# Preparing the padding columns of the scratch tile used for the block-transposed token sums of the first residual's first part

A Trainium2 kernel in raw Bass, reviewed for correctness before it was run.

## The reference

~~~python
import math
import jax, jax.numpy as jnp
from jax import lax
import numpy as np
D_MODEL = 1024
BATCH = 1
SEQ = 256
DEPTH = 2
N_MIXERS = 2
N_META = 16
RMS_EPS = 1e-6
RET_HEADS = 4
RET_QK_DIM = D_MODEL // RET_HEADS
RET_V_DIM = 2 * D_MODEL // RET_HEADS
RET_CHUNK = 128
ROPE_BASE = 10000.0
LRU_WIDTH = D_MODEL
LRU_BLOCKS = 4
LRU_BLOCK_W = LRU_WIDTH // LRU_BLOCKS
LRU_C = 8.0
LRU_CONV_W = 4
LRU_CONV_LEFT = 2
FFN_HIDDEN = 3 * D_MODEL
FFN_CONV_W = 3
FFN_CONV_LEFT = 1
N_RET = (DEPTH + 1) // 2
N_LRU = DEPTH // 2
kernel_name = "hybrid_retention_rglru_convffn_encoder"
def rmsnorm(x, g):
    xf = x.astype(jnp.float32)
    y = xf * lax.rsqrt(jnp.mean(xf * xf, axis=-1, keepdims=True) + RMS_EPS)
    return (y * g.astype(jnp.float32)).astype(x.dtype)
def dwconv(x, w, b, left):
    K, C = w.shape
    y = lax.conv_general_dilated(
        x, w.astype(x.dtype)[:, None, :], window_strides=(1,),
        padding=[(left, K - 1 - left)], dimension_numbers=("NWC", "WIO", "NWC"),
        feature_group_count=C)
    return y + b.astype(x.dtype)
def rotary(x, pos):
    d = x.shape[-1]
    inv = ROPE_BASE ** (-jnp.arange(0, d, 2, dtype=jnp.float32) / d)
    ang = pos[:, None] * inv[None, :]
    cos = jnp.cos(ang)[None, :, None, :]
    sin = jnp.sin(ang)[None, :, None, :]
    x1, x2 = x[..., : d // 2], x[..., d // 2:]
    return jnp.concatenate([x1 * cos - x2 * sin, x2 * cos + x1 * sin], axis=-1)
def retention_one_direction(q, k, v, log_gamma, include_diag):
    B, H, Tp, dk = q.shape
    dv = v.shape[-1]
    C = RET_CHUNK
    N = Tp // C
    idx = jnp.arange(C, dtype=jnp.float32)
    diff = idx[:, None] - idx[None, :]
    mask = diff >= 0 if include_diag else diff > 0
    lg = log_gamma[:, None, None]
    intra_decay = jnp.where(mask[None], jnp.exp(lg * jnp.maximum(diff, 0.0)[None]), 0.0)
    q_decay = jnp.exp(log_gamma[:, None] * (idx + 1.0)[None])[..., None]
    k_decay = jnp.exp(log_gamma[:, None] * (C - 1.0 - idx)[None])[..., None]
    chunk_decay = jnp.exp(log_gamma * C)[:, None, None]
    def to_chunks(t):
        return t.reshape(B, H, N, C, t.shape[-1]).transpose(2, 0, 1, 3, 4)
    def body(R, inp):
        qc, kc, vc = inp
        s = jnp.einsum("bhid,bhjd->bhij", qc, kc) * intra_decay
        o = jnp.einsum("bhij,bhje->bhie", s, vc) + jnp.einsum("bhid,bhde->bhie", qc, R) * q_decay
        R = chunk_decay * R + jnp.einsum("bhjd,bhje->bhde", kc * k_decay, vc)
        return R, o
    R0 = jnp.zeros((B, H, dk, dv), jnp.float32)
    _, o = lax.scan(body, R0, (to_chunks(q), to_chunks(k), to_chunks(v)))
    return o.transpose(1, 2, 0, 3, 4).reshape(B, H, Tp, dv)
def retention_mixer(h, w_in, w_out, pos):
    B, T, _ = h.shape
    proj = h @ w_in
    q, k, v, g = jnp.split(proj, [D_MODEL, 2 * D_MODEL, 4 * D_MODEL], axis=-1)
    q = rotary(q.astype(jnp.float32).reshape(B, T, RET_HEADS, RET_QK_DIM), pos)
    k = rotary(k.astype(jnp.float32).reshape(B, T, RET_HEADS, RET_QK_DIM), pos) * (RET_QK_DIM ** -0.5)
    v = v.astype(jnp.float32).reshape(B, T, RET_HEADS, RET_V_DIM)
    pad = (-T) % RET_CHUNK
    def prep(t):
        return jnp.pad(t.transpose(0, 2, 1, 3), ((0, 0), (0, 0), (pad, 0), (0, 0)))
    q, k, v = prep(q), prep(k), prep(v)
    log_gamma = jnp.log1p(-jnp.exp2(-5.0 - jnp.arange(RET_HEADS, dtype=jnp.float32)))
    fwd = retention_one_direction(q, k, v, log_gamma, True)
    flip = lambda t: jnp.flip(t, axis=2)
    bwd = flip(retention_one_direction(flip(q), flip(k), flip(v), log_gamma, False))
    o = (fwd + bwd)[:, :, pad:].transpose(0, 2, 1, 3)
    mu = jnp.mean(o, axis=-1, keepdims=True)
    var = jnp.var(o, axis=-1, keepdims=True)
    o = ((o - mu) * lax.rsqrt(var + RMS_EPS)).reshape(B, T, RET_HEADS * RET_V_DIM)
    y = jax.nn.silu(g.astype(jnp.float32)) * o
    return y.astype(h.dtype) @ w_out
def rglru_one_direction(x, w_a, b_a, w_i, b_i, lam, reverse):
    B, T, R = x.shape
    xb = x.reshape(B, T, LRU_BLOCKS, LRU_BLOCK_W)
    ga = jnp.einsum("btnd,nde->btne", xb, w_a.astype(jnp.float32)).reshape(B, T, R) + b_a.astype(jnp.float32)
    gi = jnp.einsum("btnd,nde->btne", xb, w_i.astype(jnp.float32)).reshape(B, T, R) + b_i.astype(jnp.float32)
    r = jax.nn.sigmoid(ga)
    i = jax.nn.sigmoid(gi)
    log_a = -LRU_C * r * jax.nn.softplus(-lam.astype(jnp.float32))
    a = jnp.exp(log_a)
    u = jnp.sqrt(-jnp.expm1(2.0 * log_a)) * (i * x)
    def combine(e1, e2):
        a1, b1 = e1
        a2, b2 = e2
        return a1 * a2, a2 * b1 + b2
    _, hs = lax.associative_scan(combine, (a, u), reverse=reverse, axis=1)
    return hs
def rglru_mixer(h, w_in, conv_w, conv_b, w_a, b_a, w_i, b_i, lam, w_out):
    proj = h @ w_in
    gate, xr = jnp.split(proj, 2, axis=-1)
    xr = dwconv(xr, conv_w, conv_b, LRU_CONV_LEFT).astype(jnp.float32)
    y = (rglru_one_direction(xr, w_a[0], b_a[0], w_i[0], b_i[0], lam[0], False)
         + rglru_one_direction(xr, w_a[1], b_a[1], w_i[1], b_i[1], lam[1], True))
    y = y * jax.nn.gelu(gate.astype(jnp.float32), approximate=True)
    return y.astype(h.dtype) @ w_out
def conv_ffn(h, w_in, conv_w, conv_b, w_out):
    u = dwconv(h @ w_in, conv_w, conv_b, FFN_CONV_LEFT)
    val, gate = jnp.split(u, 2, axis=-1)
    return (jax.nn.gelu(gate, approximate=True) * val) @ w_out
def setup_inputs(seed: int = 0) -> dict:
    key = jax.random.key(seed)
    ks = jax.random.split(key, 20)
    D, R, F, NB, bw = D_MODEL, LRU_WIDTH, FFN_HIDDEN, LRU_BLOCKS, LRU_BLOCK_W
    nrm = jax.random.normal
    a0 = jax.random.uniform(ks[12], (N_LRU, 2, R), jnp.float32, 0.9, 0.999)
    p = a0 ** (1.0 / LRU_C)
    lam = jnp.log(p) - jnp.log1p(-p)
    return {
        "x": nrm(ks[0], (BATCH, SEQ, D), jnp.float32),
        "meta_tokens": nrm(ks[1], (N_META, D), jnp.float32),
        "norm_gains": 1.0 + 0.05 * nrm(ks[2], (DEPTH, 4, D), jnp.float32),
        "ret_w_in": nrm(ks[3], (N_RET, D, 6 * D), jnp.float32) * D ** -0.5,
        "ret_w_out": nrm(ks[4], (N_RET, 2 * D, D), jnp.float32) * (2 * D) ** -0.5,
        "lru_w_in": nrm(ks[5], (N_LRU, D, 2 * R), jnp.float32) * D ** -0.5,
        "lru_conv_w": nrm(ks[6], (N_LRU, LRU_CONV_W, R), jnp.float32) * LRU_CONV_W ** -0.5,
        "lru_conv_b": 0.01 * nrm(ks[7], (N_LRU, R), jnp.float32),
        "lru_w_a": nrm(ks[8], (N_LRU, 2, NB, bw, bw), jnp.float32) * bw ** -0.5,
        "lru_b_a": 0.01 * nrm(ks[9], (N_LRU, 2, R), jnp.float32),
        "lru_w_i": nrm(ks[10], (N_LRU, 2, NB, bw, bw), jnp.float32) * bw ** -0.5,
        "lru_b_i": 0.01 * nrm(ks[11], (N_LRU, 2, R), jnp.float32),
        "lru_lambda": lam,
        "lru_w_out": nrm(ks[13], (N_LRU, R, D), jnp.float32) * R ** -0.5,
        "ffn_w_in": nrm(ks[14], (DEPTH, D, 2 * F), jnp.float32) * D ** -0.5,
        "ffn_conv_w": nrm(ks[15], (DEPTH, FFN_CONV_W, 2 * F), jnp.float32) * FFN_CONV_W ** -0.5,
        "ffn_conv_b": 0.01 * nrm(ks[16], (DEPTH, 2 * F), jnp.float32),
        "ffn_w_out": nrm(ks[17], (DEPTH, F, D), jnp.float32) * F ** -0.5,
    }
def reference(x, meta_tokens, norm_gains, ret_w_in, ret_w_out, lru_w_in, lru_conv_w,
              lru_conv_b, lru_w_a, lru_b_a, lru_w_i, lru_b_i, lru_lambda, lru_w_out,
              ffn_w_in, ffn_conv_w, ffn_conv_b, ffn_w_out):
    B = x.shape[0]
    meta = jnp.broadcast_to(meta_tokens.astype(x.dtype)[None], (B, N_META, D_MODEL))
    h = jnp.concatenate([meta, x], axis=1)
    pos = jnp.arange(h.shape[1], dtype=jnp.float32)
    for i in range(DEPTH):
        g = norm_gains[i]
        j = i // N_MIXERS
        a = rmsnorm(h, g[0])
        if i % N_MIXERS == 0:
            m = retention_mixer(a, ret_w_in[j], ret_w_out[j], pos)
        else:
            m = rglru_mixer(a, lru_w_in[j], lru_conv_w[j], lru_conv_b[j], lru_w_a[j],
                            lru_b_a[j], lru_w_i[j], lru_b_i[j], lru_lambda[j], lru_w_out[j])
        h = h + rmsnorm(m, g[1])
        f = conv_ffn(rmsnorm(h, g[2]), ffn_w_in[i], ffn_conv_w[i], ffn_conv_b[i], ffn_w_out[i])
        h = h + rmsnorm(f, g[3])
    return h[:, N_META:]
_drawn_inputs = setup_inputs
def setup_inputs(seed=0):
    import zlib
    import numpy as np
    out = dict(_drawn_inputs(seed))
    spreads = {}
    factors = {'lru_b_a': 45.412, 'lru_b_i': 27.139, 'ffn_conv_b': 3.056}
    for name, (base, spread) in spreads.items():
        noise = np.random.default_rng([zlib.crc32(name.encode()), seed]).standard_normal(out[name].shape)
        drawn = base * np.exp(spread * noise) if base else spread * noise
        out[name] = __import__('jax').numpy.asarray(drawn.astype(out[name].dtype))
    for name, factor in factors.items():
        out[name] = (out[name] * factor).astype(out[name].dtype)
    return out
~~~

## The kernel before

This version read memory that it had not written, or went out of bounds:

~~~text
RuntimeError: Attempt to read data for sbuf tensor rs0 (id: 27) accessed memory that's partially uninitialized
~~~

Parts that the change does not touch are left out, as marked.

~~~python
from contextlib import ExitStack
import concourse.bass as bass
from concourse import mybir
import numpy as np
F32 = mybir.dt.float32
F16 = mybir.dt.float16
ALU = mybir.AluOpType
ACTF = mybir.ActivationFunctionType
AX_X = mybir.AxisListType.X
P = 128
BANK = 512
EPS = 1e-6
W_SCALE = 2.0 ** 6
A_SCALE = 2.0 ** 4
UNSCALE = 1.0 / (W_SCALE * A_SCALE)
D = 1024
SEQ = 256
META = 16
T = SEQ + META
DT = D // P
HEADS = 4
FFN = 3 * D
FT = FFN // P
LRU_TAPS, LRU_LEFT = 4, 2
LRU_BLOCKS = 4
EDGE = 32
TOK_TILES = [(0, P), (P, P), (T - EDGE, EDGE)]
KEY_TILES = [slice(0, P), slice(P, 2 * P)]
NTT = len(TOK_TILES)
HEAD_V = 2 * D // HEADS
DECAY_W = 2 * P + T
BLOCK = 32
TURNED = (0, 1, 3)
TOK_BLOCKS = -(-T // BLOCK)
PART_BLOCKS = -(-(T - 96) // BLOCK)
KC = 8
CW = 512
SUB = 4
RET_IN = [3 * h for h in range(HEADS)]
RET_OUT = 3 * HEADS
FFN_CHUNKS = 2 * FFN // CW
FFN_OUT_K = FFN // (KC * P)
# ... lines 43 to 49 left out
CHUNKS = FFN1_OUT + 2 * FFN_OUT_K
PE_ORDER = (list(range(FFN0_OUT)) + FFN0_OUT_AT + [XR0, XR1, GT0, GT1, LRU_OUT, LRU_OUT + 1]
            + list(range(FFN1_IN, CHUNKS)))
RANK = {c: n for n, c in enumerate(PE_ORDER)}
RING = [c for c in PE_ORDER if c not in (FFN0_IN, XR0, XR1, GT0, LRU_OUT + 1, FFN1_IN + 1)]
RING_RANK = {c: n for n, c in enumerate(RING)}
# ... lines 56 to 61 left out
JOIN_ORDER = (2, 3, 0, 1, 4, 5, 6, 7)
SPLIT = T - 96
NORM_BASE = (0, DT, 3 * DT, 5 * DT)
PARTS = (slice(0, SPLIT), slice(SPLIT, T))
STAGGERED = (RET_OUT + 3, ffn_out(0, 2 * FFN_OUT_K - 1), GT1)
def freed(c, q):
    return used(before(c), SUB - 1 if before(c) in STAGGERED else q)
RET_OUT_ORDER = [(0, 0), (0, 1), (1, 0), (1, 1)]
_order = ([("pre", 0)] + [("head", h) for h in range(HEADS)] + [("post", 0, 0), ("post", 0, 1), ("pre", 1)]
          + [("post", 1, 0), ("post", 1, 1), ("pre", 2), ("post", 2), ("pre", 3)])
ESTIMATE = {which: n + 1 for n, which in enumerate(_order)}
MEAN = {which: n + 1 for n, which in enumerate(w for w in _order if w[0] != "head")}
Y_FFN = [HEADS, HEADS + FFN_CHUNKS + 4]
Y_LRU = HEADS + FFN_CHUNKS
LRU_PARS = 88
TOKEN_LOADS = [(0, 1), (1, 1), (2, 2), (4, 2), (6, 2)]
HALF = KC // 2 * CW
FIRST_ROWS = [(k, 1) for k in range(KC - 2)] + [(KC - 2, 2)]
TOKEN_LOAD_OF = [n for n, (_, count) in enumerate(TOKEN_LOADS) for _ in range(count)]
# ... lines 81 to 84 left out
def build(nc, tokens, gains, lru_pars, ffn_pars, chunks, ident, rope, decay, out):
    ctx = ExitStack()
    with ctx:
        def sb(name, shape, dt=F32):
            return ctx.enter_context(nc.sbuf_tensor(name, shape, dt))
        def sem(name):
            return ctx.enter_context(nc.semaphore(name))
# ... lines 92 to 111 left out
        est_warm = sb("est_warm", [P, 1])
        rs0 = sb("rs0", [P, T])
        rs1 = sb("rs1", [P, T])
        roots = sb("roots", [P, T + TOK_BLOCKS * BLOCK])
        rs = roots[:, T:]
        rs_in = roots[:, 0:T]
        sq_sum = sb("sq_sum", [P, T])
        tok_part = rs1[:, BLOCK:BLOCK + TOK_BLOCKS]
        cpar = sb("cpar", [P, 2, FFN_CHUNKS, 16])
        fin_s = sb("fin_s", [P, 8, 2])
# ... lines 122 to 157 left out
        R_HI, R_LO, R_KEY = 32, 64, 96
# ... lines 159 to 199 left out
        ps = ctx.enter_context(nc.psum_tensor("ps", [P, 8, BANK], F32))
        X, Y = 0, 4
        GATE_SET = [X, Y, X, Y, Y, X, Y, X]
        STAT = X
        STAT_IN = [X + 3, X + 3, Y + 3, Y + 3]
        HEAD_BANKS = [(X, Y), (Y, X), (X, Y), (Y, X)]
        FULL = [X, Y]
        PART_BANK = [(Y, X), (X, Y)]
        FFN_BANKS = [(Y, X), (X, Y)]
# ... lines 209 to 212 left out
        LAST = X + 2
        LAST_PARTS = (slice(0, 3 * BANK // 4), slice(3 * BANK // 4, BANK))
        def gain(norm, dt):
            return gains_sb[:, norm * DT + dt:norm * DT + dt + 1]
        LC, LB, LBA, LBI, LL = 0, 32, 40, 56, 72
# ... lines 218 to 409 left out
        def _(act):
# ... lines 411 to 425 left out
            def estimate(bank, t0, up, n_up, n, times=1.0):
                act.wait_ge(up, n_up)
                if n > 1:
                    act.wait_ge(rs_made, n - 1)
                act.activation(rs0[:, t0:T], ps[:, bank, t0:T], ACTF.Abs_reciprocal_sqrt, scale=times,
                               bias=eps_sb[:, 0:1]).then_inc(rs_est, 1)
            def estimate_blocks(bank, up, n_up, n, size, at=0, blocks=TOK_BLOCKS):
                act.wait_ge(up, n_up)
                if n > 1:
                    act.wait_ge(rs_made, n - 1)
                act.activation(rs0[:, 0:blocks], ps[:, bank, at:at + blocks], ACTF.Abs_reciprocal_sqrt,
                               scale=1.0 / size, bias=eps_sb[:, 0:1]).then_inc(rs_est, 1)
            def load_estimate_table():
# ... lines 439 to 471 left out
            def estimate_part(i, part):
                n = ESTIMATE[("post", i, part)]
                act.wait_ge(ms_up, MEAN[("post", i, part)])
                act.wait_ge(rs_made, n - 1)
                act.activation(rs0[:, PARTS[part]], part_mean(i, part, PARTS[part]), ACTF.Abs_reciprocal_sqrt,
                               bias=eps_sb[:, 0:1]).then_inc(rs_est, 1)
            def estimate_input(i, t0):
# ... lines 479 to 511 left out
            def join_first(c):
# ... lines 513 to 516 left out
                estimate_blocks(PART_BANK[0][0], ms_up, MEAN[("post", 0, 0)], ESTIMATE[("post", 0, 0)], D, BANK // 2,
                                PART_BLOCKS)
                prep(FFN0_IN + 1, 0)
                prep(FFN0_IN + 1, 1)
# ... lines 521 to 841 left out
                        if (n, q) not in ((0, 0), (0, 1)):
                            prep(c + 2, q)
                if n == 2 * FFN_OUT_K - 2:
                    load_estimate_table()
                if n == FFN_OUT_K:
                    for tt in range(2):
                        act.wait_ge(w_used, used(FFN1_OUT + FFN_OUT_K - 1))
                        fin_square(X + tt, slice(0, BANK), fin_s[:, 0, tt:tt + 1], tt)
            act.wait_ge(w_used, used(CHUNKS - 1, 0))
            fin_square(Y, slice(0, BANK), fin_s[:, 1, 0:1], 2)
            fin_estimate(0, fin_s[:, 1, 0:1], fin_s[:, 6, 0:1], 3, 1)
            act.wait_ge(w_used, used(CHUNKS - 1, 1))
            fin_square(Y + 1, LAST_PARTS[0], fin_s[:, 1, 1:2], 3)
            act.wait_ge(w_used, used(CHUNKS - 1))
            fin_square(LAST, LAST_PARTS[1], fin_s[:, 2, 1:2], 4)
            fin_estimate(1, fin_s[:, 2, 1:2], fin_s[:, 7, 1:2], 5, 2)
        @block.vector
        def _(dve):
            step = [0]
            def mark(ins):
                step[0] += 1
                ins.then_inc(dve_step, 1)
                return step[0]
            def after(n):
                dve.wait_ge(dve_step, n)
            def link(ins):
                after(mark(ins))
            def prep(c, q, i=0):
                dve.wait_ge(whi_made, SUB * c + q + 1 + 2 * SUB * i)
                if c in (GW0, GW1):
                    dve.wait_ge(fylo_made, FFN_CHUNKS)
                elif c >= 2 and c not in elsewhere:
                    dve.wait_ge(w_used, freed(c, q) + 2 * SUB * i)
                dve.scalar_tensor_tensor(out=part(1, c, q), in0=flat(stage, c, q), scalar=W_SCALE, in1=part(0, c, q),
                                         op0=ALU.mult, op1=ALU.subtract).then_inc(wlo_made, 1)
            def rsqrt(to, bank, t0, n, times=1.0):
                dve.wait_ge(rs_est, n)
                if times == 1.0:
                    link(dve.tensor_tensor(rs1[:, t0:T], rs0[:, t0:T], rs0[:, t0:T], ALU.mult))
                else:
                    link(dve.scalar_tensor_tensor(out=rs1[:, t0:T], in0=rs0[:, t0:T], scalar=times, in1=rs0[:, t0:T],
                                                  op0=ALU.mult, op1=ALU.mult))
                link(dve.scalar_tensor_tensor(out=rs1[:, t0:T], in0=ps[:, bank, t0:T], scalar=EPS / times,
                                              in1=rs1[:, t0:T], op0=ALU.add, op1=ALU.mult))
                dve.scalar_tensor_tensor(out=to[:, t0:T], in0=rs1[:, t0:T], scalar=3.0, in1=rs0[:, t0:T],
                                         op0=ALU.subtract, op1=ALU.mult).then_inc(rs_made, 1)
                dve.wait_ge(rs_made, n)
            def token_blocks(v):
                flat = v.rearrange("p a t -> p (a t)")
                turned = flat[:, 2 * T:2 * T + TOK_BLOCKS * BLOCK]
                link(dve.transpose(turned, flat[:, 0:TOK_BLOCKS * BLOCK]))
                return dve.tensor_reduce(out=tok_part, in_=turned.rearrange("p (b j) -> p b j", j=BLOCK),
                                         op=ALU.add, axis=AX_X)
            def rsqrt_blocks(to, bank, n, size, at=0, blocks=TOK_BLOCKS):
                est, root = rs0[:, 0:blocks], rs1[:, 0:blocks]
                dve.wait_ge(rs_est, n)
                link(dve.scalar_tensor_tensor(out=root, in0=est, scalar=1.0 / size, in1=est, op0=ALU.mult, op1=ALU.mult))
                link(dve.scalar_tensor_tensor(out=root, in0=ps[:, bank, at:at + blocks], scalar=EPS * size, in1=root,
                                              op0=ALU.add, op1=ALU.mult))
                link(dve.scalar_tensor_tensor(out=root, in0=root, scalar=3.0, in1=est, op0=ALU.subtract, op1=ALU.mult))
                dve.transpose(to.rearrange("p (b j) -> p b j", j=BLOCK),
                              root.unsqueeze(2).to_broadcast([P, blocks, BLOCK])).then_inc(rs_made, 1)
                dve.wait_ge(rs_made, n)
            def rsqrt_input(i, t0):
                if i in TURNED:
                    rsqrt_blocks(roots[:, 0:TOK_BLOCKS * BLOCK], STAT_IN[i], ESTIMATE[("pre", i)], D)
                else:
                    rsqrt(rs_in, STAT_IN[i], t0, ESTIMATE[("pre", i)])
            def norm_low(i, n, dt, t0):
                dve.wait_ge(ahi_made, NORM_BASE[i] + n + 1)
                dve.scalar_tensor_tensor(out=a_lo[:, dt, t0:T], in0=hT[:, dt, t0:T], scalar=gain(2 * i, dt),
                                         in1=a_hi[:, dt, t0:T], op0=ALU.mult,
                                         op1=ALU.subtract).then_inc(alo_made, 1)
            def out_scale(i, t0):
                for dt in range(4):
                    dve.wait_ge(m_sq, i * DT + dt + 1)
                    last = dve.tensor_scalar(mT[:, dt, t0:T], ps[:, FULL[i] + dt, t0:T], gain(2 * i + 1, dt), None,
                                             ALU.mult)
                last.then_inc(m_scaled, 1)
            def rsqrt_part(i, part):
                cols = PARTS[part]
                dve.wait_ge(rs_est, ESTIMATE[("post", i, part)])
                link(dve.tensor_tensor(rs1[:, cols], rs0[:, cols], rs0[:, cols], ALU.mult))
                link(dve.scalar_tensor_tensor(out=rs1[:, cols], in0=part_mean(i, part, cols), scalar=EPS,
                                              in1=rs1[:, cols], op0=ALU.add, op1=ALU.mult))
                dve.scalar_tensor_tensor(out=rs[:, cols], in0=rs1[:, cols], scalar=3.0, in1=rs0[:, cols],
                                         op0=ALU.subtract, op1=ALU.mult).then_inc(rs_made, 1)
                dve.wait_ge(rs_made, ESTIMATE[("post", i, part)])
            def part_low(i, part, pair):
                dve.wait_ge(ahi_made, (i + 1) * DT + DT * (i + part) + 2 * pair + 2)
                for dt in (2 * pair, 2 * pair + 1):
                    last = dve.scalar_tensor_tensor(out=a_lo[:, dt, PARTS[part]], in0=hT[:, dt, PARTS[part]],
                                                    scalar=gain(2 * i + 2, dt), in1=a_hi[:, dt, PARTS[part]],
                                                    op0=ALU.mult, op1=ALU.subtract)
                last.then_inc(alo_made, 2)
            def residual_part(i, part):
                cols = PARTS[part]
                dve.wait_ge(m_scaled, i + 1)
                for pair in range(4):
                    two = slice(2 * pair, 2 * pair + 2)
                    if pair >= 2:
                        dve.wait_ge(m_part, 8 * i + 4 * part + 2 * pair - 2)
                    link(dve.tensor_tensor(mT[:, two, cols], mT[:, two, cols],
                                           rs[:, cols].unsqueeze(1).to_broadcast([P, 2, cols.stop - cols.start]),
                                           ALU.mult))
                    dve.tensor_tensor(hT[:, two, cols], hT[:, two, cols], mT[:, two, cols],
                                      ALU.add).then_inc(h_new, 1)
                    if pair:
                        part_low(i, part, pair - 1)
                    if (i, part, pair) == (0, 0, 1):
                        prep(FFN0_IN + 1, 0)
            def part_blocks():
                cols = PARTS[0]
                dve.wait_ge(m_sq, DT)
                dve.wait_ge(part_added, 3)
                link(dve.tensor_tensor(rs0[:, cols], sq[:, 4, cols], sq[:, DT - 1, cols], ALU.add))
                turned = rs1[:, 2 * BLOCK:(2 + PART_BLOCKS) * BLOCK]
                link(dve.transpose(turned, rs0[:, 0:PART_BLOCKS * BLOCK]))
                dve.tensor_reduce(out=tok_part[:, 0:PART_BLOCKS], in_=turned.rearrange("p (b j) -> p b j", j=BLOCK),
                                  op=ALU.add, axis=AX_X).then_inc(part_turned, 1)
            def part_add(i, n):
                cols = PARTS[0]
                if n == 3:
                    dve.wait_ge(sum_m, 2 * i + 1)
                    more = sq_sum[:, cols]
                else:
                    dve.wait_ge(m_sq, i * DT + 5 + n)
                    more = sq[:, 4 + n, cols]
                if n > 1:
                    dve.wait_ge(part_added, 3 * i + n - 1)
                dve.tensor_tensor(sq[:, 4, cols], sq[:, 4, cols], more, ALU.add).then_inc(part_added, 1)
            def residual_parts(i):
                if i:
                    rsqrt_part(i, 0)
                else:
                    rsqrt_blocks(rs[:, 0:PART_BLOCKS * BLOCK], PART_BANK[0][0], ESTIMATE[("post", 0, 0)], D, BANK // 2,
                                 PART_BLOCKS)
                residual_part(i, 0)
                rsqrt_part(i, 1)
                part_low(i, 0, 3)
                residual_part(i, 1)
                if i == 0:
                    prep(FFN0_IN + 1, 1)
                two, four = sq[:, 0:2, :], sq[:, 4:6, :]
                dve.wait_ge(h_sq, (i + 1) * DT + 6)
                mark(dve.tensor_tensor(two, two, sq[:, 2:4, :], ALU.add))
                part_low(i, 1, 3)
                dve.wait_ge(h_sq, (i + 2) * DT)
                link(dve.tensor_tensor(four, four, sq[:, 6:8, :], ALU.add))
                link(dve.tensor_tensor(two, two, four, ALU.add))
                if i + 1 in TURNED:
                    link(dve.tensor_tensor(sq[:, 0, :], sq[:, 0, :], sq[:, 1, :], ALU.add))
                    token_blocks(sq).then_inc(sum_h, 1)
                else:
                    dve.tensor_tensor(sq_sum[:], sq[:, 0, :], sq[:, 1, :], ALU.add).then_inc(sum_h, 1)
            def residual(i, t0):
                rsqrt(rs, STAT, t0, ESTIMATE[("post", i)])
                def scaled(n, count):
                    tiles = slice(JOIN_ORDER[n], JOIN_ORDER[n] + count)
                    dve.wait_ge(m_scaled, i + JOIN_ORDER[n] + count)
                    return dve.tensor_tensor(mT[:, tiles, t0:T], mT[:, tiles, t0:T],
                                             rs[:, t0:T].unsqueeze(1).to_broadcast([P, count, T - t0]), ALU.mult)
                def added(n, count):
                    tiles = slice(JOIN_ORDER[n], JOIN_ORDER[n] + count)
                    dve.tensor_tensor(hT[:, tiles, t0:T], hT[:, tiles, t0:T], mT[:, tiles, t0:T],
                                      ALU.add).then_inc(h_new, count)
                def low(n):
                    norm_low(i + 1, n, JOIN_ORDER[n], t0)
                for n in range(4):
                    link(scaled(n, 1))
                    added(n, 1)
                    if n:
                        low(n - 1)
                step_four = mark(scaled(4, 2))
                low(3)
                after(step_four)
                added(4, 2)
                step_six = mark(scaled(6, 2))
                low(4)
                after(step_six)
                added(6, 2)
                low(5)
                low(6)
                prep(FFN1_IN, 2)
                prep(FFN1_IN, 3)
                low(7)
                two, four, six = sq[:, 0:2, t0:T], sq[:, 2:4, t0:T], sq[:, 4:6, t0:T]
                if i == 2:
                    prep(FFN1_IN + 1, 0)
                dve.wait_ge(h_sq, (i + 1) * DT + 4)
                mark(dve.tensor_tensor(two, two, four, ALU.add))
                if i == 2:
                    prep(FFN1_IN + 1, 1)
                    prep(FFN1_IN + 1, 2)
                dve.wait_ge(h_sq, (i + 2) * DT)
                link(dve.tensor_tensor(six, six, sq[:, 6:8, t0:T], ALU.add))
                link(dve.tensor_tensor(two, two, six, ALU.add))
                link(dve.tensor_tensor(sq[:, 0, t0:T], sq[:, 0, t0:T], sq[:, 1, t0:T], ALU.add))
                token_blocks(sq).then_inc(sum_h, 1)
            dve.memset(eps_sb[:], EPS).then_inc(eps_set, 1)
            dve.wait_ge(x_landed[0], 16)
            norms = gains_sb.rearrange("p (i w d) -> p i w d", w=2, d=DT)
            dve.tensor_scalar(a_hi[:, 0, :], hT[:, 0, :], gain(0, 0), A_SCALE, ALU.mult, ALU.mult).then_inc(ahi_made, 1)
            dve.wait_ge(ahi_made, 1)
            dve.tensor_scalar(norms[:, :, 0, :], norms[:, :, 0, :], A_SCALE, None, ALU.mult).then_inc(gain_ready, 1)
            dve.tensor_scalar(norms[:, :, 1, :], norms[:, :, 1, :], -UNSCALE / 2, None, ALU.mult)
            dve.wait_ge(gain_ready, 1)
            for dt in range(DT):
                norm_low(0, dt, dt, 0)
                if dt < KC - 2:
                    if dt % 2:
                        dve.wait_ge(whi_made, dt // 2 + 1)
                    else:
                        dve.wait_ge(even_high, dt // 2 + 1)
                    dve.scalar_tensor_tensor(out=w_lo[0][:, dt, :], in0=stage[0][:, dt, :], scalar=W_SCALE,
                                             in1=w_hi[0][:, dt, :], op0=ALU.mult,
                                             op1=ALU.subtract).then_inc(wlo_made if dt % 2 else even_low, 1)
            prep(0, 3)
            for n in range(2):
                dve.wait_ge(h_sq, 4 * n + 4)
                dve.tensor_tensor(sq[:, 4 * n:4 * n + 2, :], sq[:, 4 * n:4 * n + 2, :], sq[:, 4 * n + 2:4 * n + 4, :],
                                  ALU.add).then_inc(sq_pair, 1)
            prep(1, 0)
            dve.wait_ge(sq_pair, 2)
            dve.tensor_tensor(sq[:, 0:2, :], sq[:, 0:2, :], sq[:, 4:6, :], ALU.add).then_inc(sq_pair, 1)
            prep(1, 1)
            dve.wait_ge(sq_pair, 3)
            link(dve.tensor_tensor(sq[:, 0, :], sq[:, 0, :], sq[:, 1, :], ALU.add))
            token_blocks(sq).then_inc(sum_h, 1)
            prep(1, 2)
            rsqrt_input(0, 0)
            prep(1, 3)
            def times_rs(dst, first, t0=0):
                return dve.tensor_tensor(dst[:, :, t0:T], ps[:, first:first + 4, t0:T],
                                         rs_in[:, t0:T].unsqueeze(1).to_broadcast([P, 4, T - t0]), ALU.mult)
            def v_evict(h):
                bank = HEAD_BANKS[h][0] if h else Y
                dve.wait_ge(w_used, used(RET_IN[h]))
                dve.transpose(v_blocks, ps[:, bank:bank + 4, 0:2 * P])
                dve.transpose(v_edge, ps[:, bank:bank + 4, T - 32:T]).then_inc(v_out, 1)
            def head_gated(h):
                bank = HEAD_BANKS[h][0]
                dve.wait_ge(g_silu, h + 1)
                dve.wait_ge(o_sq, h + 1)
                if h:
                    dve.wait_ge(ylo_made, h)
                dve.scalar_tensor_tensor(out=oT, in0=ps[:, bank:bank + 4, 0:T], scalar=-0.5 / A_SCALE, in1=gT,
                                         op0=ALU.mult, op1=ALU.mult).then_inc(o_gated, 1)
            def head_y(h):
                dve.wait_ge(o_gated, h + 1)
                dve.tensor_tensor(oT, oT, rs[:, 0:T].unsqueeze(1).to_broadcast([P, 4, T]),
                                  ALU.mult).then_inc(y_raw, 1)
            def head_low(h):
                dve.wait_ge(yhi_made, h + 1)
                dve.tensor_tensor(y_lo[:, 4 * h:4 * h + 4, :], oT, y_hi[:, 4 * h:4 * h + 4, :],
                                  ALU.subtract).then_inc(ylo_made, 1)
            def parameters():
                dve.wait_ge(par_landed, 32)
                taps = cpar.rearrange("p l c (t g n) -> p (l c) t g n", t=4, g=2)
                for g in range(2):
                    scale = A_SCALE if g == 0 else 1.0
                    last = dve.tensor_scalar(taps[:, :, 0:3, g, :], taps[:, :, 0:3, g, :], scale * -UNSCALE / 2, None,
                                             ALU.mult)
                last = dve.tensor_scalar(taps[:, :, 3, 0, :], taps[:, :, 3, 0, :], A_SCALE, None, ALU.mult)
                last.then_inc(par_raw, 1)
                link(dve.tensor_scalar(par[:, LC:LC + 32], par[:, LC:LC + 32], -0.5 * UNSCALE * A_SCALE, None,
                                       ALU.mult))
                dve.tensor_scalar(par[:, LBA:LL], par[:, LBA:LL], 0.5, None, ALU.mult)
                dve.tensor_scalar(par[:, LB:LB + 8], par[:, LB:LB + 8], A_SCALE, None,
                                  ALU.mult).then_inc(par_ready, 1)
            t_, z, z2, p_ = lam[:, 1, :], lam[:, 2, :], lam[:, 3, :], lam[:, 4, :]
            def lru_series():
                dve.wait_ge(lam_exp, 1)
                link(dve.tensor_scalar(z, t_, 2.0, None, ALU.add))
                link(dve.reciprocal(z2, z))
                link(dve.tensor_tensor(z, t_, z2, ALU.mult))
                link(dve.tensor_tensor(z2, z, z, ALU.mult))
                link(dve.tensor_scalar(p_, z2, 1.0 / 19, None, ALU.mult))
                for n in range(17, 1, -2):
                    link(dve.scalar_tensor_tensor(out=p_, in0=p_, scalar=1.0 / n, in1=z2, op0=ALU.add,
                                                  op1=ALU.mult))
            def lru_rates():
                link(dve.scalar_tensor_tensor(out=p_, in0=p_, scalar=1.0, in1=z, op0=ALU.add, op1=ALU.mult))
                link(dve.tensor_scalar(z, par[:, LL:LL + 16], -1.0, 0.0, ALU.mult, ALU.max))
                link(dve.scalar_tensor_tensor(out=z2, in0=p_, scalar=2.0, in1=z, op0=ALU.mult, op1=ALU.add))
                dve.tensor_scalar(spc[:, 0, :], z2, 2.0, None, ALU.mult)
                dve.tensor_scalar(spc[:, 1, :], z2, -4.0, None, ALU.mult).then_inc(par_ready, 1)
            cos = rope_sb[:, 0:1, :].to_broadcast([P, 2, T])
            sin = rope_sb[:, 1:2, :].to_broadcast([P, 2, T])
            v_evict(0)
            dve.wait_ge(table_landed, 16)
            link(dve.tensor_tensor(rope_sb[:], rope_sb[:], rs_in[:].unsqueeze(1).to_broadcast([P, 2, T]),
                                   ALU.mult))
            for h in range(HEADS):
                c = RET_IN[h]
                A, G = HEAD_BANKS[h]
                def qk_low(x):
                    dve.wait_ge(qkhi_made, 2 * h + x + 1)
                    dve.tensor_tensor(halves(qk_lo, x), halves(rotq, x), halves(qk_hi, x),
                                      ALU.subtract).then_inc(qklo_made, 1)
                prep(c + 2, 0)
                if h == 0:
                    dve.wait_ge(rst_up, 1)
                    for n, (_, m) in enumerate(TOK_TILES):
                        last = dve.tensor_scalar(rs_tok[0:m, n:n + 1], ps[0:m, Y + 3, n * P:n * P + 1],
                                                 -0.5 * UNSCALE * A_SCALE, None, ALU.mult)
                    link(last)
                    dve.memset(rs_tok[0:EDGE - META, 2:3], 0.0).then_inc(rst_made, 1)
                prep(c + 2, 1)
                prep(c + 2, 2)
                if h:
                    head_gated(h - 1)
                prep(c + 2, 3)
                prep(c + 3, 0)
                if h:
                    prep(c + 3, 1)
                    prep(c + 3, 2)
                qk = ps[:, A:A + 4, 0:T].rearrange("p (g x) t -> p x g t", x=2)
                rot = rotq.rearrange("p (g x) t -> p x g t", x=2)
                dve.wait_ge(w_used, used(c + 1))
                for x, op in ((0, ALU.subtract), (1, ALU.add)):
                    mark(dve.tensor_tensor(rot[:, x], qk[:, x], cos, ALU.mult))
                    link(dve.tensor_tensor(rotp[:, x], qk[:, 1 - x], sin, ALU.mult))
                    dve.tensor_tensor(rot[:, x], rot[:, x], rotp[:, x], op).then_inc(rot_done, 1)
                qk_low(0)
                qk_low(1)
                dve.tensor_tensor(last_keys[:, :, 1, :], rotq[:, 2:4, T - EDGE:T], qk_hi[:, 2:4, T - EDGE:T],
                                  ALU.subtract).then_inc(last_lo, 1)
                prep(c + 3, 3 if h else 1)
                if h:
                    dve.wait_ge(sum_o, h)
                    token_blocks(osq).then_inc(o_turned, 1)
                def gates_out():
                    dve.wait_ge(w_used, used(c + 2))
                    times_rs(gT, G).then_inc(g_out, 1)
                def v_halves():
                    for n, (_, m) in enumerate(TOK_TILES):
                        dve.wait_ge(vs_out, NTT * h + n + 1)
                        dve.tensor_scalar(vsum[0:m, n, 1:2], vsum[0:m, n, 0:1], -1.0 / HEAD_V, None,
                                          ALU.mult).then_inc(vmean, 1)
                    for n, (_, m) in enumerate(TOK_TILES):
                        if h and n == 2:
                            gates_out()
                        dve.wait_ge(vhi_made, NTT * h + n + 1)
                        to = v_lo4[0:m, n] if n < 2 else v_hi4[R_LO:R_LO + m, n]
                        last = dve.scalar_tensor_tensor(out=to, in0=vs[n][0:m], scalar=vsum[0:m, n, 1:2],
                                                        in1=v_hi4[0:m, n], op0=ALU.add, op1=ALU.subtract)
                    last.then_inc(vlo_made, 1)
                if h:
                    v_halves()
                else:
                    gates_out()
                    prep(c + 3, 2)
                dve.wait_ge(s_up, h + 1)
                if h == 0:
                    dve.wait_ge(decay_landed, 16)
                for n, m, first_key in ((0, P, 0), (1, P, P), (2, EDGE, T - EDGE)):
                    last = dve.tensor_tensor(sT[0:m, n, :], ps[0:m, A + n, 0:T],
                                             decay_sb[0:m, h, 2 * P - first_key:2 * P - first_key + T], ALU.mult)
                last.then_inc(s_dec, 1)
                dve.tensor_tensor(s_hi[R_KEY:P, 2, :], ps[EDGE:2 * EDGE, A + 2, 0:T],
                                  decay_sb[EDGE:2 * EDGE, h, 2 * P - T + 2 * EDGE:2 * P + 2 * EDGE], ALU.mult)
                if h:
                    rsqrt_blocks(rs, A + 3, ESTIMATE[("head", h - 1)], HEAD_V)
                else:
                    prep(c + 3, 3)
                    v_halves()
                dve.wait_ge(shi_made, h + 1)
                dve.tensor_tensor(s_lo[:, 0:2, :], sT[:, 0:2, :], s_hi[:, 0:2, :], ALU.subtract)
                dve.tensor_tensor(s_hi[R_HI:R_HI + EDGE, 2, :], sT[0:EDGE, 2, :], s_hi[0:EDGE, 2, :],
                                  ALU.subtract).then_inc(slo_made, 1)
                if h:
                    head_y(h - 1)
                prep(c + 4, 0)
                if h + 1 < HEADS:
                    prep(c + 4, 1)
                    prep(c + 4, 2)
                    if h == 0:
                        v_evict(h + 1)
                if h:
                    head_low(h - 1)
                if h + 1 < HEADS:
                    prep(c + 4, 3)
                    if h:
                        v_evict(h + 1)
                else:
                    prep(c + 4, 1)
                    dve.wait_ge(o_sq, HEADS)
                    link(dve.tensor_tensor(osq[:, 0:2, :], osq[:, 0:2, :], osq[:, 2:4, :], ALU.add))
                    summed = mark(dve.tensor_tensor(osq[:, 0, :], osq[:, 0, :], osq[:, 1, :], ALU.add))
                    head_gated(h)
                    after(summed)
                    token_blocks(osq).then_inc(o_turned, 1)
                    prep(c + 4, 2)
            c = RET_OUT
            rsqrt_blocks(rs, Y, ESTIMATE[("head", HEADS - 1)], HEAD_V)
            head_y(HEADS - 1)
            prep(c + 1, 3)
            head_low(HEADS - 1)
            for q in range(SUB):
                prep(c + 2, q)
# ... lines 1243 to 1542 left out
        def _(pe):
# ... lines 1544 to 1675 left out
            def part_sum(i, part):
                if (i, part) == (0, 0):
                    pe.wait_ge(ones_set, 1)
                    pe.wait_ge(part_turned, 1)
                    pe.matmul(part_mean(0, 0, PARTS[0])[:, 0:PART_BLOCKS], ident_sb[:, P:2 * P],
                              tok_part[:, 0:PART_BLOCKS], start=True, stop=True).then_inc(ms_up, 1)
                    return
                o = part_mean(i, part, PARTS[part])
# ... lines 1684 to 1765 left out
            for h in range(HEADS):
                c = RET_IN[h]
                A, G = HEAD_BANKS[h]
# ... lines 1769 to 2040 left out
def constants():
    ident = np.concatenate([np.eye(P), np.tile(np.eye(BLOCK), (P // BLOCK, P // BLOCK))], 1).astype(np.float32)
# ... lines 2043 to 2050 left out
def kernel(**inputs):
# ... lines 2052 to 2057 left out
    for name, a in named.items():
        arrays[f"in_{name}"] = a
        args.append(nc.dram_tensor(f"in_{name}", a.shape, mybir.dt.from_np(a.dtype), kind="ExternalInput").ap())
    args.append(nc.dram_tensor("out", (1, SEQ, D), F32, kind="ExternalOutput").ap())
# ... lines 2062 to 2065 left out
~~~

## The change

The first part of the first residual covers 176 tokens, which is five and a half 32-column blocks. Its sum of squares is built in `rs0`, turned in 32x32 blocks and reduced, so the transpose takes six whole blocks. The added instruction zeroes the half block of `rs0` past the last token once at the start of the vector program. The transpose then reads only defined values, and the padding adds nothing to the real tokens.

~~~diff
--- before.py
+++ after.py
@@ -1038,8 +1038,9 @@
                 link(dve.tensor_tensor(two, two, six, ALU.add))
                 link(dve.tensor_tensor(sq[:, 0, t0:T], sq[:, 0, t0:T], sq[:, 1, t0:T], ALU.add))
                 token_blocks(sq).then_inc(sum_h, 1)
             dve.memset(eps_sb[:], EPS).then_inc(eps_set, 1)
+            link(dve.memset(rs0[:, SPLIT:PART_BLOCKS * BLOCK], 0.0))
             dve.wait_ge(x_landed[0], 16)
             norms = gains_sb.rearrange("p (i w d) -> p i w d", w=2, d=DT)
             dve.tensor_scalar(a_hi[:, 0, :], hT[:, 0, :], gain(0, 0), A_SCALE, ALU.mult, ALU.mult).then_inc(ahi_made, 1)
             dve.wait_ge(ahi_made, 1)
~~~

## The check

The check is the build for the chip, then a run in the instruction-level simulator with its race detector on. The run must end, and the outputs must be finite and agree with the reference within bounds. The ways it can end:

A. it passes
B. a data race: two accesses to the same memory (SBUF, PSUM or DRAM) that nothing orders, a PSUM bank conflict among them
C. a semaphore race: a wait that different increments can meet, or an increment or clear that is not ordered with a wait and can change what the wait sees
D. deadlock or hang: instructions wait on each other for ever, whether the build finds the cycle, the simulator stops, or the run times out
E. NaN or inf turns up in an output or on the way
F. wrong values: finite, but they differ from the reference by more than the check allows
G. a read of memory that was never written or still holds another tile's data, or an access out of bounds
H. the build refuses the kernel: no space, an operand or instruction that the hardware rules do not allow, or a check of the builder such as low-precision accumulation
I. the chip stops the program with an error

## The review, before the run

**Extent of the fill.** `T` is 272, so `SPLIT = T - 96` is 176. `PART_BLOCKS` is ceil(176/32) = 6, and six blocks are 192 columns. `part_blocks` writes `rs0[:, cols]` for 0:176, then runs `dve.transpose(turned, rs0[:, 0:PART_BLOCKS * BLOCK])`, which reads 0:192. The memset covers 176:192 on all 128 partitions, exactly the missing part. In the shown code this transpose is the only read of `rs0` wider than its writer.

**Does the fill survive until the read?** Before ("post", 0, 0) the estimates are ("pre", 0) and four heads. Input 0 is in `TURNED`, and the heads use `rsqrt_blocks` at the default width, so ACT should write only `rs0[:, 0:9]`. The first write over 176:192 is `estimate_part(0, 1)`, which fills 176:272. It waits for `rs_made` at n - 1, after the transpose. No later trip needs the zeros: only `(i, part) == (0, 0)` takes the turned path.

**Ordering of the memset.** It is wrapped in `link`, which increments `dve_step` and waits for that value. The later same-engine transpose and the later ACT write are therefore both ordered behind it. `mark` numbers steps from `step[0]`, so one more increment at the front shifts every later target equally. A hard-coded `dve_step` value elsewhere would break; none is visible.

**`rs0` between engines.** DVE writes 0:176 after `rsqrt_blocks` for head 3 has waited on `rs_est`. ACT writes 0:6 only after `ms_up`. PE raises that after `part_turned`, which follows the linked transpose.

**`rs1`.** `turned` is columns 64:256, `tok_part[:, 0:6]` is 32:38, and `root` is 0:6, so the three are disjoint. PE's read of `tok_part` ends before `ms_up`, and DVE touches `rs1` again only after `rs_est`. `rsqrt_part(0, 1)` rewrites 176:272 behind the same chain.

**Padding values.** Tokens 176 to 191 give a sum of 0. The estimate is about 1/sqrt(1e-6) = 1000, the product with `EPS * size` is 1, and the root is (1 - 3) * 1000 = -2000, which is finite. The result lands in `rs[:, 176:192]`. `residual_part(0, 0)` reads only 0:176, and `rsqrt_part(0, 1)` overwrites 176:272 before the second part uses it. `rs` is 288 wide, so 192 fits.

**Sum and scaling.** `part_add` folds `sq` 5, `sq` 6 and `sq_sum` into `sq` 4; `part_blocks` adds `sq` 7 after `part_added` reaches 3 and `m_sq` reaches 8. All eight tiles are counted once. The block transpose and reduction put a token's sum on partition j of its quadrant, and the tiled identity adds the four quadrants. `scale=1.0 / size` and `EPS * size` use raw sums consistently, and the sign and factor -2 match `rsqrt_part`.

**Progress.** The earlier run stopped at a read of `rs0`, which fits the transpose in `part_blocks`. Its waits were then met. The remaining chain is `part_turned`, `ms_up`, `rs_est`, `rs_made`, each with a visible producer; `MEAN` and `ESTIMATE` give 2 and 6 for this step.

**Least trusted place.** The PSUM location deserves the least trust. PE writes `part_mean(0, 0, PARTS[0])[:, 0:PART_BLOCKS]`, while ACT and DVE read bank `PART_BANK[0][0]` at `BANK // 2`. The body of `part_mean` is not shown, so the agreement on column 256 is inferred. Traffic from other matmuls in bank Y at that time is also out of sight. The Trainium skill's PSUM page says two engines in one bank and quadrant at once is an error. This path had not yet executed when the earlier run stopped.

**Legality.** A 16-column fp32 memset in SBUF is ordinary. It adds no space and the names are module constants.

Chances: A 0.81, B 0.06, C 0.01, D 0.03, E 0.01, F 0.03, G 0.04, H 0.005, I 0.005.

Forecast: A

## The result

The version passed the check. It also gave the right result on a Trainium2 chip.

## Why

The comparison of the two runs decides the main point. The version before stopped on a read of `rs0` that was partially uninitialised. The only change is the memset of `rs0[:, SPLIT:PART_BLOCKS * BLOCK]`, and the new version passes.

**The width of the read.** `part_blocks` writes `rs0[:, cols]` over columns 0:176, because `SPLIT` is 272 - 96. It then runs `dve.transpose(turned, rs0[:, 0:PART_BLOCKS * BLOCK])`, which reads 0:192. Columns 176:192 had no earlier writer in the printed code: `estimate_blocks` at its default width fills only 0:9, and the printed readers of the input 0 and head estimates use that width, though the ScalarE calls themselves are left out. The memset closes exactly that gap. An end one column short would leave the transpose with an unwritten column (not run).

The whole-sequence path had no such gap. `token_blocks` reads `flat[:, 0:TOK_BLOCKS * BLOCK]`, which is 288 columns of a flattened tile. Its last 16 columns come from the next tile, which has been written.

**Why the padding must be finite.** The block transpose and the reduction put token t on partition t mod 32 of each quadrant. The padding therefore lands on partitions 16 to 31 of each quadrant, in column 5, and real tokens 160 to 175 occupy the other half of the same column. PE then multiplies by `ident_sb[:, P:2 * P]`, whose zeros separate the halves. A zero weight removes a finite value but not a NaN, so a NaN in the padding would reach the real tokens of that column (not run). With zeros the padding's root comes out near (1 - 3) * 1000 = -2000, which is finite. It is stored in `rs[:, 176:192]`, which `residual_part(0, 0)` does not read. `rsqrt_part(0, 1)` writes 176:272 before the second part uses it.

**Order of the fill.** The memset is inside `link`, so VectorE waits for its `dve_step` increment before going on. The counter comes from `step[0]`, so later targets shift together. A plain memset would leave the later transpose without that explicit wait, and whether another wait would cover it was not run.

**Reuse of `rs0` by ScalarE.** `estimate_blocks` for ("post", 0, 0) waits for `ms_up` at 2 and `rs_made` at 5. PE raises that `ms_up` after `part_turned`, which follows the linked transpose on VectorE. ScalarE first overwrites 176:192 in `estimate_part(0, 1)`, behind `act.wait_ge(rs_made, n - 1)` with n equal to 7. That value, 6, is raised by the last transpose of `rsqrt_blocks`, after the padding has been used. A fill placed after that write without a wait could have destroyed estimates (not run).

**Scratch in `rs1`.** `root` uses 0:6, `tok_part` 32:38 and `turned` 64:256, so none overlaps another.

**Scaling.** The block path keeps raw sums and compensates with `scale=1.0 / size` and `EPS * size`. Its result carries the same factor of -2 as `rsqrt_part`, which the gains absorb with `-UNSCALE / 2`. The agreement with the reference supports this.

**What is not settled.** The body of `part_mean` and the traffic in its bank are outside the printed lines. The pass shows that the addresses agree and that no conflict was found there, but not which lines ensure it. The error names the tensor and not the instruction, so tying it to this transpose is an inference from the code and the cure.

## On a chip

This version also gave the right result on a Trainium2 chip, so little stays open here for the inputs that were run. The Trainium skill's page on VectorE perf modes says that, of two consecutive instructions on that engine with no semaphore between them, the second can read stale data of the first on the chip. Here many VectorE instructions lie between the memset and the transpose, and `link` supplies a wait as well. Whether the version without the memset would have gone wrong on a chip is not shown.

## The review in hindsight

The forecast was right. The deciding step was the match of the memset's 176:192 with the transpose's 0:192 and the writer's 0:176, followed by the check that nothing overwrites the zeros before the transpose and that nothing needs them afterwards.

There is one real gap. Under "Sum and scaling" the review says "the tiled identity adds the four quadrants" and goes no further. The same matmul multiplies the padding partitions by zero on the way to the real tokens of column 5, so the padding has to be finite, not only written. The review did show that the padding value is 0, so its conclusion stands, but it did not say why that value matters to the real tokens.

The place it trusted least, the PSUM location of `part_mean`, held. Its body is left out, so keeping a small chance for a fault there was reasonable.

## What to carry to other kernels

When an operation works in whole blocks, compare the rounded-up width of its read with the exact width of its writer, and look for who wrote the remainder. When padding is added, check that it is finite wherever a later matmul multiplies it by zero, that its write is ordered before the wide read, and that no other use of the scratch tile overwrites it in between. A tile whose flattened neighbour supplies the remainder can hide the need for padding, which then appears when the same step is moved to a separate tile.
